# Two-layer transformer trunk with attention mixers, squared-ReLU MLPs and RMS norms

A Trainium2 kernel in Tile, and a series of changes to it. Each change is traced through the code, then its result is given.

The kernel keeps 256 tokens of the residual stream transposed in `xT` and walks one list, `stream`, of weight chunks through two mixers and two MLPs. Each chunk is loaded by DMA into `raw`, split into a high part by ScalarE and a low part by VectorE, and multiplied on TensorE into a two-slot PSUM tag; loads run 7 chunks ahead, the high split 4 and the low split 3. When a block's last chunk is consumed, its `done` function evacuates PSUM, and `Jobs` spreads the remaining work (norms, rotary, softmax) over later chunks as generators that `tick` steps by due time and TensorE budget, or that `need` forces. RMS sums are built by ScalarE squares and VectorE adds in `acc` tiles and reduced over partitions by matmuls against `ones` in `sum_squares`. Tile derives the semaphores from tile accesses, and under `tc.manual_schedule()` the engines follow the order in which the code issues, so slot reuse depends on when each job is stepped.

## The inputs

The reference program's inputs, by name, type and shape:

~~~text
x: float32 [1, 256, 2048]
attn_norm: float32 [2, 2048]
mlp_norm: float32 [2, 2048]
w_up: float32 [2, 2048, 8192]
w_down: float32 [2, 8192, 2048]
ev_w_in: float32 [1, 2048, 4160]
ev_q_norm: float32 [1, 512]
ev_w_uq: float32 [1, 512, 1536]
ev_kv_norm: float32 [1, 512]
ev_w_ukv: float32 [1, 512, 2048]
ev_w_out: float32 [1, 2048, 2048]
od_w_in: float32 [1, 2048, 5888]
od_sinks: float32 [1, 16]
od_w_out: float32 [1, 1536, 2048]
final_norm: float32 [2048]
~~~

## The kernel

This version passes the check below.

~~~python
import math
from contextlib import ExitStack
import numpy as np
import concourse.bass as bass
import concourse.tile as tile
from concourse import mybir
from concourse._compat import with_exitstack
F32 = mybir.dt.float32
F32R = mybir.dt.float32r
AF = mybir.ActivationFunctionType
OP = mybir.AluOpType
X = mybir.AxisListType.X
P = 128
T = 256
D = 2048
KT = D // P
FF = 8192
EPS = 1e-6
BIG = 1e37
RAW_BUFS, HI_BUFS, LO_BUFS = 5, 5, 4
LO_AHEAD = LO_BUFS - 1
HI_AHEAD = HI_BUFS - 1
LOAD_AHEAD = RAW_BUFS + LO_AHEAD - 1
def slopes(n):
    return [float(2.0 ** (-8.0 * (i + 1) / n)) for i in range(n)]
class Jobs:
    def __init__(self, budget):
        self.t, self.budget = 0, budget
        self.jobs, self.done, self.owner = [], set(), {}
    def spawn(self, gen, keys=(), delay=0, pe=0.0):
        job = [gen, self.t + delay, pe]
        self.jobs.append(job)
        for k in keys:
            self.owner[k] = job
    def step(self, job):
        try:
            delay, pe = next(job[0])
            job[1], job[2] = self.t + delay, pe
        except StopIteration:
            self.jobs.remove(job)
    def need(self, key):
        while key not in self.done:
            self.step(self.owner[key])
    def tick(self):
        self.t += 1
        used = 0.0
        for job in list(self.jobs):
            while job in self.jobs and job[1] <= self.t:
                if job[2] and used and used + job[2] > self.budget:
                    break
                used += job[2]
                self.step(job)
    def drain(self):
        while self.jobs:
            self.step(self.jobs[0])
class Block:
    def __init__(self, kind, chunks, mov, done, split=None, pre=None):
        self.kind, self.chunks, self.mov, self.done = kind, chunks, mov, done
        self.split, self.pre = split, pre
        self.total = sum(len(c[1]) for c in chunks)
        self.count, self.ps = 0, None
@with_exitstack
def trunk(ctx, tc, x, attn_norm, mlp_norm, w_up, w_down, ev_w_in, ev_q_norm, ev_w_uq, ev_kv_norm,
          ev_w_ukv, ev_w_out, od_w_in, od_sinks, od_w_out, final_norm, c_misc, c_rope, c_dist, out):
    nc = tc.nc
    wts = ctx.enter_context(tc.tile_pool(name="wts", bufs=1))
    res = ctx.enter_context(tc.tile_pool(name="res", bufs=1))
    tmp = ctx.enter_context(tc.tile_pool(name="tmp", bufs=1))
    psum = ctx.enter_context(tc.tile_pool(name="psum", bufs=1, space=bass.MemoryType.PSUM))
    ctx.enter_context(tc.manual_schedule())
    jobs = Jobs(1.7)
    need = jobs.need
    act = nc.scalar.activation
    tt = nc.vector.tensor_tensor
    stt = nc.vector.scalar_tensor_tensor
    mm = nc.tensor.matmul
    def f32(ap):
        return ap.bitcast(F32)
    def side():
        return psum.tile([P, 2, 512], F32, name="side", bufs=2)
    def temp():
        return tmp.tile([P, 2, T], F32, name="t", bufs=3)
    def split_into(dst, src, scale=1.0):
        act(dst[:, :, 0:T], src, AF.Copy, scale=scale)
        tt(dst[:, :, T:], src, f32(dst[:, :, 0:T]), op=OP.subtract)
    xr = x.rearrange("b (t p) d -> p (b t) d", p=P)
    x_stack = ExitStack()
    xin_pool = x_stack.enter_context(tc.tile_pool(name="xin", bufs=1, reuse_waits="tile"))
    xin = []
    for b in range(8):
        xin.append(xin_pool.tile([P, 2, T], F32, name=f"xin{b}"))
    misc = res.tile([P, 3, P], F32, name="misc")
    nc.scalar.dma_start(misc, c_misc)
    ident, perm, ones = misc[:, 0], misc[:, 1], misc[:, 2]
    NG = 72
    grow = xin_pool.tile([NG, P], F32, name="grow")
    nc.scalar.dma_start(grow[0:32], attn_norm.rearrange("l (k p) -> (l k) p", p=P))
    nc.gpsimd.dma_start(grow[32:64], mlp_norm.rearrange("l (k p) -> (l k) p", p=P))
    nc.gpsimd.dma_start(grow[64:68], ev_q_norm.rearrange("l (k p) -> (l k) p", p=P))
    nc.gpsimd.dma_start(grow[68:72], ev_kv_norm.rearrange("l (k p) -> (l k) p", p=P))
    for b in range(8):
        nc.sync.dma_start(xin[b], xr[:, :, b * T:(b + 1) * T])
    mhalf = res.tile([P, 2], F32, name="mhalf")
    nc.vector.memset(mhalf, -0.5)
    xT = [res.tile([P, 2, T], F32, name=f"xT{b}") for b in range(8)]
    st = {}
    def new_phase():
        st["xs"] = [None] * 8
        st["acc"] = res.tile([P, 2, T], F32, name="acc", bufs=1)
        st["n"] = st.get("n", 0) + 1
    def make_xs(b, g0):
        n, acc, xs_list = st["n"], st["acc"], st["xs"]
        xs = xs_list[b] = res.tile([P, 2, 2 * T], F32R, name=f"xs{b}")
        for j in range(2):
            g = gT[:, g0 + 2 * b + j:g0 + 2 * b + j + 1]
            act(xs[:, j, 0:T], xT[b][:, j], AF.Copy, scale=g)
            stt(xs[:, j, T:], xT[b][:, j], g, f32(xs[:, j, 0:T]), op0=OP.mult, op1=OP.subtract)
        jobs.done.add(("xs", n, b))
        squares(b)
    def squares(b):
        acc = st["acc"]
        if b == 0:
            act(acc, xT[b], AF.Square)
        else:
            t = temp()
            act(t, xT[b], AF.Square)
            st["sq"] = t
            tt(acc, acc, t, op=OP.add)
    def sum_squares(acc, ms, size):
        ps = side()
        for tok in range(2):
            for j in range(2):
                mm(ps[:, 0, tok:tok + 1], acc[:, j, tok * P:(tok + 1) * P], ones[:, 0:1],
                   start=(j == 0), stop=(j == 1))
        nc.vector.tensor_scalar(ms, ps[:, 0, 0:2], 1.0 / size, EPS, op0=OP.mult, op1=OP.add)
    def broadcast(r, rB):
        ps = side()
        for tok in range(2):
            nc.tensor.transpose(ps[:, 0, tok * P:(tok + 1) * P],
                                r[:, tok:tok + 1].to_broadcast([P, P]), ident)
        act(rB, ps[:, 0, 0:T], AF.Copy)
    def norm_job(n, power):
        acc = st["acc"]
        ms = tmp.tile([P, 2], F32, name="ms", bufs=2)
        sum_squares(acc, ms, D)
        r = res.tile([P, 2], F32, name="r", bufs=2)
        if power == 1:
            nc.vector.reciprocal(r, ms)
        else:
            nc.gpsimd.tensor_tensor(r, ms, mhalf, op=OP.pow)
        st["r"] = r
        yield 1, 0.3
        rB = res.tile([P, T], F32, name="rB", bufs=2)
        broadcast(r, rB)
        st["rB"] = rB
        jobs.done.add(("rB", n))
    def start_norm(power):
        n = st["n"]
        jobs.spawn(norm_job(n, power), keys=[("rB", n)], delay=2, pe=0.6)
    def x_job(b, g0, power):
        yield 1, 0
        make_xs(b, g0)
        if b == 7:
            start_norm(power)
    def x_done(b, g0, power):
        if b == 0:
            new_phase()
        jobs.spawn(x_job(b, g0, power), keys=[("xs", st["n"], b)])
        jobs.step(jobs.owner[("xs", st["n"], b)])
    def xs_of(n):
        def mov(kt):
            need(("xs", n, kt // 2))
            return st["xs"][kt // 2][:, kt % 2]
        return mov
    def w_chunks(w, c0, kts, per=4):
        view = w.rearrange("(k p) c -> p k c", p=P)
        res_ = []
        for i in range(0, len(kts), per):
            ks = kts[i:i + per]
            def load(raw, a=ks[0], n=len(ks)):
                nc.sync.dma_start(raw.rearrange("p (k c) -> p k c", c=T)[:, 0:n], view[:, a:a + n, c0:c0 + T])
            res_.append((load, ks))
        return res_
    def evac(ps, dst, scale=None, rB=None):
        t = temp()
        act(t, ps[:, :, T:], AF.Copy, scale=1.0 if scale is None else scale)
        o = dst if rB is None else t
        if scale is None:
            tt(o, ps[:, :, 0:T], t, op=OP.add)
        else:
            stt(o, ps[:, :, 0:T], scale, t, op0=OP.mult, op1=OP.add)
        if rB is not None:
            tt(dst, t, rB[:, None, :].to_broadcast([P, 2, T]), op=OP.mult)
    def scores(pairs, dist, cs, u):
        ps = side()
        for h in range(2):
            n = len(pairs[h])
            for i, (q, k) in enumerate(pairs[h]):
                mm(ps[:, h, 0:P], q[:, 0:P], k[:, 0:P], start=(i == 0), stop=(i == n - 1))
            for i, (q, k) in enumerate(pairs[h]):
                mm(ps[:, h, P:3 * P], q[:, P:T], k, start=(i == 0), stop=(i == n - 1))
        for h in range(2):
            stt(u[:, h], dist, cs[h], ps[:, h, 0:3 * P], op0=OP.mult, op1=OP.add)
    def neg_max(u, nm):
        nc.vector.tensor_reduce(nm[:, 0], u[:, :, 0:P], axis=X, op=OP.max, negate=True)
        nc.vector.tensor_reduce(nm[:, 1], u[:, :, P:], axis=X, op=OP.max, negate=True)
    def exps(u, nm, l):
        for h in range(2):
            act(u[:, h, 0:P], u[:, h, 0:P], AF.Exp, bias=nm[:, 0, h:h + 1], accum_out=l[:, 0, h:h + 1])
            act(u[:, h, P:], u[:, h, P:], AF.Exp, bias=nm[:, 1, h:h + 1], accum_out=l[:, 1, h:h + 1])
    def normalise(u, rl):
        for h in range(2):
            nc.vector.tensor_scalar(u[:, h, 0:P], u[:, h, 0:P], rl[:, 0, h:h + 1], None, op0=OP.mult)
            nc.vector.tensor_scalar(u[:, h, P:], u[:, h, P:], rl[:, 1, h:h + 1], None, op0=OP.mult)
    def transpose_p(u, pT):
        ps = side()
        for h in range(2):
            for i in range(3):
                nc.tensor.transpose(ps[:, h, i * P:(i + 1) * P], u[:, h, i * P:(i + 1) * P], ident)
        act(pT, ps[:, :, 0:3 * P], AF.Copy)
    def att_job(pool, pairs, dist, cs, v, dst, keys, cost, sink=None):
        u = pool.tile([P, 2, 3 * P], F32, name="u", bufs=2)
        nm = pool.tile([P, 2, 2], F32, name="nm", bufs=3)
        l = pool.tile([P, 2, 2], F32, name="l", bufs=3)
        scores(pairs, dist, cs, u)
        neg_max(u, nm)
        if sink is not None:
            nsk = sink.unsqueeze(1).to_broadcast([P, 2, 2])
            tt(nm, nm, nsk, op=OP.min)
            e = pool.tile([P, 2, 2], F32, name="e", bufs=3)
            tt(e, nm, nsk, op=OP.subtract)
        yield 1, 0
        exps(u, nm, l)
        if sink is not None:
            act(e, e, AF.Exp)
        yield 1, 0
        if sink is not None:
            tt(l, l, e, op=OP.add)
        rl = pool.tile([P, 2, 2], F32, name="rl", bufs=3)
        nc.vector.reciprocal(rl, l)
        normalise(u, rl)
        yield 1, 0.7
        pT = pool.tile([P, 2, 3 * P], F32, name="pT", bufs=2)
        transpose_p(u, pT)
        yield 1, 1.3
        ps = side()
        n = dst.shape[1]
        for h in range(2):
            o = ps[:, 0, (h % n) * T:(h % n + 1) * T]
            mm(o, v(h, 0), pT[:, h, 0:T], start=(n == 2 or h == 0), stop=False)
            mm(o[:, P:T], v(h, 1), pT[:, h, T:3 * P], start=False, stop=(n == 2 or h == 1))
        split_into(dst, ps[:, 0, 0:n * T].rearrange("p (n t) -> p n t", t=T))
        for k in keys:
            jobs.done.add(k)
    stream = []
    def add(block):
        for i in range(len(block.chunks)):
            stream.append((block, i))
    def hook(f):
        stream.append((None, f))
    def default_split(raw, hi, lo):
        yield lambda: act(hi, raw, AF.Copy)
        yield lambda: tt(lo, raw, f32(hi), op=OP.subtract)
    def consume(block, i, hi, lo):
        if block.ps is None:
            block.ps = psum.tile([P, 2, 512], F32, name="mm", bufs=2)
        ps = block.ps
        w = P if block.kind == "K" else T
        hi = hi.rearrange("p (k c) -> p k c", c=w)
        lo = lo.rearrange("p (k c) -> p k c", c=w)
        for n, kt in enumerate(block.chunks[i][1]):
            first = block.count == 0
            block.count += 1
            last = block.count == block.total
            m = block.mov(kt)
            if block.kind == "N":
                for tok in range(2):
                    o = ps[:, tok, 0:T]
                    xh, xl = m[:, tok * P:(tok + 1) * P], m[:, T + tok * P:T + (tok + 1) * P]
                    mm(o, xh, hi[:, n], start=first, stop=False)
                    mm(o, xh, lo[:, n], start=False, stop=False)
                    mm(o, xl, hi[:, n], start=False, stop=last)
            else:
                for j in range(1 if block.kind == "K" else 2):
                    c = slice(j * P, (j + 1) * P)
                    if not last:
                        mm(ps[:, j], hi[:, n, c], m, start=first, stop=False)
                    mm(ps[:, j, 0:T], lo[:, n, c], m[:, 0:T], start=False, stop=False)
                    if last:
                        mm(ps[:, j], hi[:, n, c], m, start=False, stop=True)
        if block.count == block.total:
            block.done(ps)
    def even_mixer():
        g_attn, g_mlp = 0, 32
        pool_ctx = ExitStack()
        E = {}
        phase = {}
        def open_pool():
            pool = E["pool"] = pool_ctx.enter_context(tc.tile_pool(name="even", bufs=1, reuse_waits="tile"))
            rope = E["rope"] = pool.tile([P, 2, T], F32, name="rope")
            nc.gpsimd.dma_start(rope, c_rope)
            dist = E["dist"] = pool.tile([P, 2, 3 * P], F32, name="dist")
            nc.gpsimd.dma_start(dist, c_dist[:, 0:2])
            E["kA"] = pool.tile([P, T], F32, name="kA")
            E["kB"] = pool.tile([P, T], F32, name="kB")
            nc.gpsimd.memset(E["kA"][64:128], 0.0)
            nc.gpsimd.memset(E["kB"][0:64], 0.0)
        def qkv():
            return E["pool"].tile([P, 2, T], F32, name="qkv", bufs=8)
        n0 = 1
        mov = xs_of(n0)
        def lat_done(name, b, g0):
            def done(ps):
                need(("rB", n0))
                lat = E[name, b] = qkv()
                evac(ps, lat, rB=st["rB"])
                if b == 0:
                    acc = E[name, "acc"] = E["pool"].tile([P, 2, T], F32, name="lacc", bufs=1)
                    act(acc, lat, AF.Square)
                else:
                    t = temp()
                    act(t, lat, AF.Square)
                    acc = E[name, "acc"]
                    tt(acc, acc, t, op=OP.add)
                    jobs.spawn(lat_job(name, g0), keys=[name], delay=1, pe=0.6)
            return done
        def lat_job(name, g0):
            pool = E["pool"]
            ms = tmp.tile([P, 2], F32, name="ms", bufs=2)
            sum_squares(E[name, "acc"], ms, 512)
            r = tmp.tile([P, 2], F32, name="lr", bufs=2)
            nc.gpsimd.tensor_tensor(r, ms, mhalf, op=OP.pow)
            yield 1, 0.3
            rB = tmp.tile([P, T], F32, name="lrB", bufs=1)
            broadcast(r, rB)
            for b in range(2):
                lat = E[name, b]
                for j in range(2):
                    stt(lat[:, j], lat[:, j], gT[:, g0 + 2 * b + j:g0 + 2 * b + j + 1], rB,
                        op0=OP.mult, op1=OP.mult)
                yield 1, 0
                ls = E[name, "s", b] = pool.tile([P, 2, 2 * T], F32R, name=f"{name}s{b}")
                split_into(ls, lat)
            jobs.done.add(name)
        def lat_mov(name):
            def m(kt):
                need(name)
                return E[name, "s", kt // 2][:, kt % 2]
            return m
        for name, c0, g0 in (("latq", 0, 64), ("latkv", 512, 68)):
            for b in range(2):
                add(Block("T", w_chunks(ev_w_in, c0 + b * T, list(range(KT))), mov,
                          lat_done(name, b, g0), pre=None))
        def kpe_load(a):
            view = ev_w_in.rearrange("(k p) c -> p k c", p=P)
            return lambda raw: nc.sync.dma_start(
                raw.rearrange("p (k c) -> p k c", c=64)[:, 0:8], view[:, a:a + 8, 1024:1088])
        def kpe_split(raw, hi, lo):
            rv = raw[:, 0:512].rearrange("p (k c) -> p k c", c=64)
            hv = hi.rearrange("p (k d c) -> p k d c", d=2, c=64)
            lv = lo.rearrange("p (k d c) -> p k d c", d=2, c=64)
            def f():
                for d in range(2):
                    act(hv[:, :, d], rv, AF.Copy)
            def g():
                for d in range(2):
                    tt(lv[:, :, d], rv, f32(hv[:, :, d]), op=OP.subtract)
            yield f
            yield g
        def rotate(src, n, outs):
            ps = side()
            for j in range(n):
                mm(ps[:, 0, j * T:(j + 1) * T], perm, src[:, j], start=True, stop=True)
            b = temp()
            cosB = E["rope"][:, 0:1].to_broadcast([P, n, T])
            sinB = E["rope"][:, 1:2].to_broadcast([P, n, T])
            tt(b[:, 0:n], ps[:, 0, 0:n * T].rearrange("p (n t) -> p n t", t=T), sinB, op=OP.mult)
            tt(src, src, cosB, op=OP.mult)
            for sl, o in outs:
                tt(o, src[sl], b[sl, 0:n], op=OP.add)
        def kpe_done(ps):
            need(("rB", n0))
            kp = E["pool"].tile([P, 1, T], F32, name="kp")
            t = temp()
            act(t[:, 0], ps[:, 0, T:], AF.Copy)
            tt(t[:, 0], ps[:, 0, 0:T], t[:, 0], op=OP.add)
            tt(kp[:, 0], t[:, 0], st["rB"], op=OP.mult)
            def job():
                rotate(kp, 1, [(slice(0, 64), E["kA"][0:64].unsqueeze(1)),
                               (slice(64, 128), E["kB"][64:128].unsqueeze(1))])
                jobs.done.add("kpe")
                yield 1, 0
            jobs.spawn(job(), keys=["kpe"], delay=1, pe=0.5)
        add(Block("K", [(kpe_load(0), list(range(8))), (kpe_load(8), list(range(8, 16)))], mov, kpe_done,
                  split=kpe_split))
        sc_b, sc_a = 128.0 ** -0.5, 192.0 ** -0.5
        sl8 = slopes(8)
        oT = [None] * 8
        def dst(i):
            if oT[i] is None:
                oT[i] = E["pool"].tile([P, 2, 2 * T], F32R, name=f"oT{i}")
            return oT[i]
        def moba(pr):
            c0 = 1088 + pr * T
            S = {}
            def dq(ps):
                S["q"] = qkv()
                evac(ps, S["q"], scale=sc_b, rB=st["rB"])
            def dk(ps):
                S["k"] = qkv()
                evac(ps, S["k"], rB=st["rB"])
            def dv(ps):
                v = S["v"] = qkv()
                for tok in range(2):
                    act(v[:, tok], ps[:, tok, 0:T], AF.Copy, scale=st["r"][:, tok:tok + 1])
                q, k = S["q"], S["k"]
                i = 4 + pr
                jobs.spawn(att_job(E["pool"], [[(q[:, h], k[:, h])] for h in range(2)], E["dist"][:, 0],
                                   [-sl8[2 * pr + h] for h in range(2)],
                                   lambda h, kb: v[:, kb, h * P:(h + 1) * P], dst(i), [("eo", i)], 1.3),
                           keys=[("eo", i)], delay=0, pe=1.3)
            kk = list(range(KT))
            return [Block("T", w_chunks(ev_w_in, c0, kk), mov, dq),
                    Block("T", w_chunks(ev_w_in, c0 + 1024, kk), mov, dk),
                    Block("N", w_chunks(ev_w_in, c0 + 2048, kk), mov, dv)]
        uq = ev_w_uq.rearrange("(k p) (h c) -> p k h c", p=P, c=192)
        ukv = ev_w_ukv.rearrange("(k p) (h c) -> p k h c", p=P, c=256)
        kl = list(range(4))
        def cut(view, h0, n, a, b):
            def load(raw):
                rv = raw.rearrange("p (k h c) -> p k h c", h=n, c=b - a)
                for h in range(n):
                    nc.sync.dma_start(rv[:, :, h], view[:, :, h0 + h, a:b])
            return [(load, kl)]
        def mla_rope(r):
            def done(ps):
                qp = E["qp", r] = E["pool"].tile([P, 2, T], F32, name="qp", bufs=2)
                evac(ps, qp, scale=sc_a)
                def job():
                    rotate(qp, 2, [(slice(0, 128), qp)])
                    jobs.done.add(("qp", r))
                    yield 1, 0
                jobs.spawn(job(), keys=[("qp", r)], delay=1, pe=0.9)
            return Block("T", cut(uq, 4 * r, 4, 128, 192), lat_mov("latq"), done)
        def mla(pr):
            S = {}
            def dq(ps):
                S["q"] = qkv()
                evac(ps, S["q"], scale=sc_a)
            def dk(ps):
                S["k"] = qkv()
                evac(ps, S["k"])
            def dv(ps):
                v = S["v"] = qkv()
                act(v, ps[:, :, 0:T], AF.Copy)
                need("kpe")
                need(("qp", pr // 2))
                q, k, qp = S["q"], S["k"], E["qp", pr // 2][:, pr % 2]
                jobs.spawn(att_job(E["pool"], [[(q[:, 0], k[:, 0]), (qp, E["kA"])],
                                               [(q[:, 1], k[:, 1]), (qp, E["kB"])]], E["dist"][:, 1],
                                   [-1.0, -1.0], lambda h, kb: v[:, kb, h * P:(h + 1) * P],
                                   dst(pr), [("eo", pr)], 2.6),
                           keys=[("eo", pr)], delay=0, pe=2.6)
            return [Block("T", cut(uq, 2 * pr, 2, 0, 128), lat_mov("latq"), dq),
                    Block("T", cut(ukv, 2 * pr, 2, 0, 128), lat_mov("latkv"), dk),
                    Block("N", cut(ukv, 2 * pr, 2, 128, 256), lat_mov("latkv"), dv)]
        B = [b for pr in range(4) for b in moba(pr)]
        A = [mla(pr) for pr in range(4)]
        A = [mla_rope(0)] + A[0] + A[1] + [mla_rope(1)] + A[2] + A[3]
        for i, b in enumerate(B):
            add(b)
            if 1 <= i < 11 and A:
                add(A.pop(0))
                if i >= 7 and A:
                    add(A.pop(0))
        assert not A
        def o_mov(kt):
            need(("eo", kt // 2))
            return oT[kt // 2][:, kt % 2]
        out_proj(ev_w_out, lambda c0: w_chunks(ev_w_out, c0, list(range(KT))), o_mov, g_mlp)
        return open_pool, pool_ctx.close
    def out_proj(w, chunks, mov, g0):
        def done(b):
            def f(ps):
                tt(xT[b], ps[:, :, 0:T], xT[b], op=OP.add)
                tt(xT[b], ps[:, :, T:], xT[b], op=OP.add)
                x_done(b, g0, 1)
            return f
        blocks = [Block("T", chunks(b * T), mov, done(b)) for b in range(8)]
        n = len(blocks[0].chunks)
        for b in blocks[0:2]:
            stream.extend((b, i) for i in range(n - 1))
        for b in blocks[0:2]:
            stream.append((b, n - 1))
        for b in blocks[2:]:
            add(b)
    def odd_mixer():
        g_mlp = 48
        n0 = 3
        pool_ctx = ExitStack()
        E = {}
        mov = xs_of(n0)
        kk = list(range(KT))
        def open_pool():
            pool = E["pool"] = pool_ctx.enter_context(tc.tile_pool(name="odd", bufs=1, reuse_waits="tile"))
            dist = E["dist"] = pool.tile([P, 4, 3 * P], F32, name="odist")
            nc.gpsimd.dma_start(dist, c_dist[:, 2:6])
            sk = E["sk"] = pool.tile([P, 16], F32, name="sk")
            nc.gpsimd.dma_start(sk, od_sinks.to_broadcast([P, 16]))
            nsk = E["nsk"] = pool.tile([P, 16], F32, name="nsk")
            nc.vector.tensor_scalar(nsk, sk, -1.0, None, op0=OP.mult)
            for name, sl in (("kA", slice(64, 128)), ("kB", slice(0, 64))):
                E[name] = pool.tile([P, T], F32, name="o" + name)
                nc.gpsimd.memset(E[name][sl], 0.0)
            for name, sl in (("vA", slice(64, 128)), ("vB", slice(0, 64))):
                E[name] = pool.tile([P, 2, P], F32, name="o" + name)
                nc.gpsimd.memset(E[name][:, :, sl], 0.0)
        oC = [None] * 2
        oD = [None] * 8
        def kv_done(ps):
            need(("rB", n0))
            kv = E["pool"].tile([P, 2, T], F32, name="kv")
            evac(ps, kv, rB=st["rB"])
            def job():
                nc.vector.tensor_copy(E["kA"][0:64], kv[0:64, 0])
                nc.vector.tensor_copy(E["kB"][64:128], kv[64:128, 0])
                s = side()
                for tok in range(2):
                    nc.tensor.transpose(s[:, 0, tok * P:(tok + 1) * P], kv[:, 1, tok * P:(tok + 1) * P], ident)
                sv = s[:, 0, 0:T].rearrange("p (t c) -> p t c", c=P)
                act(E["vA"][:, :, 0:64], sv[:, :, 0:64], AF.Copy)
                act(E["vB"][:, :, 64:128], sv[:, :, 64:128], AF.Copy)
                jobs.done.add("skv")
                yield 1, 0
            jobs.spawn(job(), keys=["skv"], delay=1, pe=0.3)
        add(Block("T", w_chunks(od_w_in, 5632, kk), mov, kv_done))
        sl16 = slopes(16)
        def swa(i):
            view = od_w_in.rearrange("(k p) c -> p k c", p=P)
            chunks = []
            for a in range(0, KT, 4):
                def load(raw, a=a):
                    rv = raw.rearrange("p (k v c) -> p k v c", v=2, c=P)
                    for v in range(2):
                        c0 = 4608 + 512 * v + P * i
                        nc.sync.dma_start(rv[:, :, v], view[:, a:a + 4, c0:c0 + P])
                chunks.append((load, kk[a:a + 4]))
            def split(raw, hi, lo):
                rv = raw.rearrange("p (k v h c) -> p k v h c", k=4, v=2, h=2)
                hv = hi.rearrange("p (k h v c) -> p k h v c", k=4, v=2, h=2)
                lv = lo.rearrange("p (k h v c) -> p k h v c", k=4, v=2, h=2)
                def f():
                    for h in range(2):
                        act(hv[:, :, h], rv[:, :, :, h], AF.Copy)
                def g():
                    for h in range(2):
                        tt(lv[:, :, h], rv[:, :, :, h], f32(hv[:, :, h]), op=OP.subtract)
                yield f
                yield g
            def done(ps):
                need(("rB", n0))
                q = E["pool"].tile([P, 2, T], F32, name="qd", bufs=4)
                evac(ps, q, scale=0.125, rB=st["rB"])
                need("skv")
                for h in range(2):
                    j = 2 * i + h
                    oD[j] = E["pool"].tile([P, 1, 2 * T], F32R, name=f"oD{j}")
                    vs = (E["vA"], E["vB"])
                    jobs.spawn(att_job(E["pool"], [[(q[:, h], E["kA"])], [(q[:, h], E["kB"])]],
                                       E["dist"][:, 0], [-sl16[j], -sl16[j + 8]],
                                       lambda hh, kb: vs[hh][:, kb], oD[j], [("od", j)], 1.3,
                                       sink=E["nsk"][:, j::8]),
                               keys=[("od", j)], pe=1.3)
            return Block("T", chunks, mov, done, split=split)
        for i in range(4):
            add(swa(i))
        sl12 = slopes(12)
        sc = 128.0 ** -0.5
        def dil(sp):
            S = {"n": 0}
            blocks = []
            def tile_(name, shape, bufs):
                return E["pool"].tile(shape, F32, name=name, bufs=bufs)
            def dq(g):
                def done(ps):
                    if g == 0:
                        S["mg"] = tile_("mg", [P, 2, 2, 3], 2)
                    S["q", g] = tile_("dqk", [P, 2, T], 4)
                    evac(ps, S["q", g], scale=sc, rB=st["rB"])
                return done
            def dk(g):
                def done(ps):
                    k = S["k", g] = tile_("dqk", [P, 2, T], 4)
                    evac(ps, k, rB=st["rB"])
                    jobs.spawn(score_job(g), keys=[("ds", sp, g)], pe=1.3)
                    if g == 2:
                        jobs.spawn(soft_job(), keys=[("dp", sp)], delay=2)
                return done
            def score_job(g):
                u = S["u", g] = tile_("du", [P, 2, 3 * P], 5)
                q, k, mg = S["q", g], S["k", g], S["mg"]
                scores([[(q[:, h], k[:, h])] for h in range(2)], E["dist"][:, 1 + g],
                       [-sl12[4 * g + 2 * sp + h] for h in range(2)], u)
                nc.vector.tensor_reduce(mg[:, 0, :, g], u[:, :, 0:P], axis=X, op=OP.max)
                nc.vector.tensor_reduce(mg[:, 1, :, g], u[:, :, P:], axis=X, op=OP.max)
                jobs.done.add(("ds", sp, g))
                yield 1, 0
            def soft_job():
                for g in range(3):
                    need(("ds", sp, g))
                mg = S["mg"]
                nm = tile_("dnm", [P, 2, 2], 2)
                nc.vector.tensor_reduce(nm, mg, axis=X, op=OP.max, negate=True)
                lg = tile_("dlg", [P, 2, 2, 3], 2)
                for g in range(3):
                    exps(S["u", g], nm, lg[:, :, :, g])
                    yield 1, 0
                l = tile_("dl", [P, 2, 2], 2)
                nc.vector.tensor_reduce(l, lg, axis=X, op=OP.add)
                rl = tile_("drl", [P, 2, 2], 2)
                nc.vector.reciprocal(rl, l)
                for g in range(3):
                    normalise(S["u", g], rl)
                    yield 1, 0.7
                    pT = S["pT", g] = tile_("dpT", [P, 2, 3 * P], 3)
                    transpose_p(S["u", g], pT)
                jobs.done.add(("dp", sp))
            def dv(g):
                def done(ps):
                    v = S["v", g] = tile_("qd", [P, 2, T], 4)
                    for tok in range(2):
                        act(v[:, tok], ps[:, tok, 0:T], AF.Copy, scale=st["r"][:, tok:tok + 1])
                    if g == 2:
                        jobs.spawn(pv_job(), keys=[("oc", sp)], delay=0, pe=2.6)
                return done
            def pv_job():
                need(("dp", sp))
                ps = side()
                o = ps[:, 0].rearrange("p (h t) -> p h t", t=T)
                for h in range(2):
                    for g in range(3):
                        v, pT = S["v", g], S["pT", g]
                        mm(o[:, h], v[:, 0, h * P:(h + 1) * P], pT[:, h, 0:T], start=(g == 0), stop=False)
                        mm(o[:, h, P:T], v[:, 1, h * P:(h + 1) * P], pT[:, h, T:3 * P],
                           start=False, stop=(g == 2))
                oC[sp] = E["pool"].tile([P, 2, 2 * T], F32R, name=f"oC{sp}")
                split_into(oC[sp], o)
                jobs.done.add(("oc", sp))
                yield 1, 0
            for g in range(3):
                c0 = (4 * g + 2 * sp) * P
                blocks.append(Block("T", w_chunks(od_w_in, c0, kk), mov, dq(g)))
                blocks.append(Block("T", w_chunks(od_w_in, 1536 + c0, kk), mov, dk(g)))
            for g in range(3):
                c0 = (4 * g + 2 * sp) * P
                blocks.append(Block("N", w_chunks(od_w_in, 3072 + c0, kk), mov, dv(g)))
            return blocks
        for sp in range(2):
            for b in dil(sp):
                add(b)
        def o_chunks(c0):
            res_ = []
            for a in (0, 4):
                def load(raw, a=a):
                    rv = raw.rearrange("p (k c) -> p k c", c=T)
                    for v in range(2):
                        r0 = 512 + 512 * v + 64 * a
                        nc.sync.dma_start(rv[64 * v:64 * v + 64],
                                          od_w_out[r0:r0 + 256].rearrange("(k p) c -> p k c", p=64)[:, :, c0:c0 + T])
                res_.append((load, [4 + a + i for i in range(4)]))
            return res_ + w_chunks(od_w_out, c0, list(range(4)))
        def o_mov(kt):
            if kt < 4:
                need(("oc", kt // 2))
                return oC[kt // 2][:, kt % 2]
            need(("od", kt - 4))
            return oD[kt - 4][:, 0]
        out_proj(od_w_out, o_chunks, o_mov, g_mlp)
        return open_pool, pool_ctx.close
    def mlp(layer, last):
        n0 = 2 + 2 * layer
        mov = xs_of(n0)
        g_next = 16
        pool_ctx = ExitStack()
        E = {}
        def open_pool():
            E["pool"] = pool_ctx.enter_context(tc.tile_pool(name=f"mlp{layer}", bufs=1, reuse_waits="tile"))
            if last:
                fn = E["fn"] = E["pool"].tile([P, D], F32, name="fn")
                nc.gpsimd.dma_start(fn, final_norm.unsqueeze(0).to_broadcast([P, D]))
        NGRP = 2
        W = FF // NGRP
        nb = W // T
        hs = {}
        up, down = w_up[layer], w_down[layer]
        def up_done(grp, b):
            def f(ps):
                r = E["pool"].tile([P, 2, T], F32, name="hr", bufs=3)
                t = temp()
                act(t, ps[:, :, T:], AF.Copy)
                tt(t, ps[:, :, 0:T], t, op=OP.add)
                stt(r, t, 0.0, t, op0=OP.max, op1=OP.mult)
                def job():
                    h = hs[grp, b] = E["pool"].tile([P, 2, 2 * T], F32R, name=f"h{b}")
                    split_into(h, r)
                    jobs.done.add(("h", layer, grp, b))
                    yield 1, 0
                jobs.spawn(job(), keys=[("h", layer, grp, b)], delay=1)
            return f
        def down_done(grp, b):
            def f(ps):
                need(("rB", n0))
                t = temp()
                act(t, ps[:, :, T:], AF.Copy)
                tt(t, ps[:, :, 0:T], t, op=OP.add)
                rB = E.setdefault("rB", st["rB"])
                tt(t, t, rB[:, None, :].to_broadcast([P, 2, T]), op=OP.mult)
                tt(xT[b], xT[b], t, op=OP.add)
                if grp == NGRP - 1:
                    if last:
                        final_block(E, b)
                    else:
                        x_done(b, g_next, 2)
            return f
        for grp in range(NGRP):
            for b in range(nb):
                add(Block("T", w_chunks(up, grp * W + b * T, list(range(KT))), mov, up_done(grp, b)))
            def h_mov(kt, grp=grp):
                need(("h", layer, grp, kt // 2))
                return hs[grp, kt // 2][:, kt % 2]
            wd = down[grp * W:(grp + 1) * W]
            for b in range(8):
                add(Block("T", w_chunks(wd, b * T, list(range(W // P))), h_mov, down_done(grp, b)))
        return open_pool, pool_ctx.close
    def final_block(E, b):
        if b == 0:
            new_phase()
            st["o"] = []
        def job():
            yield 1, 0.5
            squares(b)
            ps = side()
            o = res.tile([P, 2, T], F32, name=f"xs{b}")
            st["o"].append(o)
            pv = ps[:, 0].rearrange("p (t c) -> p t c", c=T)
            for tok in range(2):
                for j in range(2):
                    nc.tensor.transpose(pv[:, tok, j * P:(j + 1) * P], xT[b][:, j, tok * P:(tok + 1) * P], ident)
            fn = E["fn"][:, b * T:(b + 1) * T]
            tt(o, pv, fn[:, None, :].to_broadcast([P, 2, T]), op=OP.mult)
            if b == 7:
                finish()
        jobs.spawn(job())
        jobs.step(jobs.jobs[-1])
    def finish():
        ms = tmp.tile([P, 2], F32, name="ms", bufs=2)
        sum_squares(st["acc"], ms, D)
        r = res.tile([P, 2], F32, name="r", bufs=2)
        nc.gpsimd.tensor_tensor(r, ms, mhalf, op=OP.pow)
        o = st["o"]
        ov = out.rearrange("b (t p) d -> p (b t) d", p=P)
        for b in range(8):
            for tok in range(2):
                s = o[b][:, tok]
                if b % 3 == 2:
                    act(s, s, AF.Copy, scale=r[:, tok:tok + 1])
                else:
                    nc.vector.tensor_scalar(s, s, r[:, tok:tok + 1], None, op0=OP.mult)
            (nc.sync if b % 2 == 0 else nc.scalar).dma_start(ov[:, :, b * T:(b + 1) * T], o[b])
    phases = []
    for f in (even_mixer, lambda: mlp(0, False), odd_mixer, lambda: mlp(1, True)):
        a = len(stream)
        opened, closed = f()
        phases.append((a, opened, closed))
    starts = {a: i for i, (a, _, _) in enumerate(phases)}
    total = len(stream)
    raws, his, los, splits = {}, {}, {}, {}
    def load(i):
        if i < total:
            block, c = stream[i]
            raws[i] = wts.tile([P, 1024], F32, name="raw", bufs=RAW_BUFS)
            block.chunks[c][0](raws[i])
    def split_hi(i):
        if i < total:
            his[i] = wts.tile([P, 1024], F32R, name="hi", bufs=HI_BUFS)
            los[i] = wts.tile([P, 1024], F32R, name="lo", bufs=LO_BUFS) if False else None
            splits[i] = None
            block, _ = stream[i]
            raw, hi = raws[i], his[i]
            if block.split is None:
                act(hi, raw, AF.Copy)
            else:
                los[i] = None
                it = block.split(raw, hi, hi)
                next(it)()
    def split_lo(i):
        if i < total:
            lo = los[i] = wts.tile([P, 1024], F32R, name="lo", bufs=LO_BUFS)
            block, _ = stream[i]
            raw, hi = raws.pop(i), his[i]
            if block.split is None:
                tt(lo, raw, f32(hi), op=OP.subtract)
            else:
                it = block.split(raw, hi, lo)
                next(it)
                next(it)()
    ps = side()
    nc.tensor.transpose(ps[:, 0, 0:NG], grow, ident[0:NG, 0:NG])
    gT = res.tile([P, NG], F32, name="gT")
    nc.vector.tensor_copy(gT, ps[:, 0, 0:NG])
    new_phase()
    for i in range(RAW_BUFS):
        load(i)
    for b in range(8):
        ps = side()
        pv = ps[:, 0].rearrange("p (j t) -> p j t", t=T)
        for j in range(2):
            for tok in range(2):
                nc.tensor.transpose(pv[:, j, tok * P:(tok + 1) * P], xin[b][:, tok, j * P:(j + 1) * P], ident)
        nc.vector.tensor_copy(xT[b], pv)
        make_xs(b, 0)
        if b < HI_AHEAD:
            split_hi(b)
        if b < LO_AHEAD:
            split_lo(b)
    start_norm(2)
    x_stack.close()
    for i in range(RAW_BUFS, LOAD_AHEAD):
        load(i)
    for i in range(total):
        if i in starts:
            p = starts[i]
            if p:
                phases[p - 1][2]()
            phases[p][1]()
        load(i + LOAD_AHEAD)
        split_hi(i + HI_AHEAD)
        split_lo(i + LO_AHEAD)
        block, c = stream[i]
        consume(block, c, his.pop(i), los.pop(i))
        jobs.tick()
    jobs.drain()
    phases[-1][2]()
_INS = ["x", "attn_norm", "mlp_norm", "w_up", "w_down", "ev_w_in", "ev_q_norm", "ev_w_uq", "ev_kv_norm",
        "ev_w_ukv", "ev_w_out", "od_w_in", "od_sinks", "od_w_out", "final_norm"]
_LAYERED = {"ev_w_in", "ev_w_uq", "ev_w_ukv", "ev_w_out", "od_w_in", "od_w_out"}
def _constants():
    misc = np.zeros((P, 3, P), np.float32)
    misc[:, 0] = np.eye(P)
    misc[:, 1] = np.eye(P)[np.arange(P) ^ 32]
    misc[:, 2] = 1.0
    half = 32
    inv = np.float32(10000.0) ** (-np.arange(half, dtype=np.float32) / np.float32(half))
    ang = np.arange(T, dtype=np.float32)[None, :] * inv.astype(np.float32)[:, None]
    cos, sin = np.cos(ang), np.sin(ang)
    rope = np.stack([np.concatenate([cos] * 4), np.concatenate([-sin, sin] * 2)], 1).astype(np.float32)
    q, k = np.arange(P)[:, None], np.arange(P)[None, :]
    d = np.concatenate([q - k, P + q - k, q - k], 1)
    ok = [d >= 0, d >= 0, (d >= 0) & (d < 128), (d >= 0) & (d <= 128),
          (d >= 0) & (d % 4 == 0), (d >= 0) & (d % 16 == 0)]
    val = [d, 0 * d, d, d, d, d]
    dist = np.stack([np.where(o, v, BIG) for o, v in zip(ok, val)], 1).astype(np.float32)
    return {"c_misc": misc, "c_rope": np.ascontiguousarray(rope), "c_dist": np.ascontiguousarray(dist)}
def kernel(**inputs):
    import concourse.bacc as bacc
    from concourse.bass_utils import run_bass_kernel_spmd
    nc = bacc.Bacc("TRN2", target_bir_lowering=False, num_devices=1)
    arrays, args = {}, []
    consts = _constants()
    for name in _INS + list(consts):
        a = np.ascontiguousarray(inputs[name] if name in inputs else consts[name])
        if name in _LAYERED:
            a = a[0]
        arrays[name] = a
        args.append(nc.dram_tensor(name, a.shape, mybir.dt.from_np(a.dtype), kind="ExternalInput").ap())
    o = nc.dram_tensor("out", (1, T, D), F32, kind="ExternalOutput").ap()
    with tile.TileContext(nc) as tc:
        trunk(tc, *args, o)
    r = run_bass_kernel_spmd(nc, [arrays], core_ids=[0])
    return r.results[0]["out"]
~~~

## The check

Each version is built for the chip and then run in the instruction-level simulator with its race detector on. The run must end, and the outputs must be finite and agree with the reference within bounds. A version can fail by a data race (a PSUM bank conflict among them), a semaphore race, a deadlock, NaN or inf, wrong values, a read of memory that it has not written, or a refusal by the build. The simulator fills memory that was never written with NaN and refuses most reads of bytes that still belong to an earlier tile. Tile gives a tile its slot at its first write; tiles of one tag take their slots in the order in which the code first writes them, while other ready work may be reordered; a deadlock over slots is found when the kernel is built.

## Change 1, to the kernel above

~~~diff
--- before.py
+++ after.py
@@ -42,7 +42,6 @@
         while key not in self.done:
             self.step(self.owner[key])
     def tick(self):
-        self.t += 1
         used = 0.0
         for job in list(self.jobs):
             while job in self.jobs and job[1] <= self.t:
@@ -50,6 +49,7 @@
                     break
                 used += job[2]
                 self.step(job)
+        self.t += 1
     def drain(self):
         while self.jobs:
             self.step(self.jobs[0])
@@ -124,8 +124,9 @@
         else:
             t = temp()
             act(t, xT[b], AF.Square)
-            st["sq"] = t
             tt(acc, acc, t, op=OP.add)
+            if b == 7:
+                tt(acc[:, 0], acc[:, 0], acc[:, 1], op=OP.add)
     def sum_squares(acc, ms, size):
         ps = side()
         for tok in range(2):
@@ -322,7 +323,8 @@
                     act(t, lat, AF.Square)
                     acc = E[name, "acc"]
                     tt(acc, acc, t, op=OP.add)
-                    jobs.spawn(lat_job(name, g0), keys=[name], delay=1, pe=0.6)
+                    tt(acc[:, 0], acc[:, 0], acc[:, 1], op=OP.add)
+                    jobs.spawn(lat_job(name, g0), keys=[name], delay=2, pe=0.6)
             return done
         def lat_job(name, g0):
             pool = E["pool"]
@@ -390,7 +392,7 @@
                                (slice(64, 128), E["kB"][64:128].unsqueeze(1))])
                 jobs.done.add("kpe")
                 yield 1, 0
-            jobs.spawn(job(), keys=["kpe"], delay=1, pe=0.5)
+            jobs.spawn(job(), keys=["kpe"], delay=2, pe=0.5)
         add(Block("K", [(kpe_load(0), list(range(8))), (kpe_load(8), list(range(8, 16)))], mov, kpe_done,
                   split=kpe_split))
         sc_b, sc_a = 128.0 ** -0.5, 192.0 ** -0.5
@@ -418,7 +420,7 @@
                 jobs.spawn(att_job(E["pool"], [[(q[:, h], k[:, h])] for h in range(2)], E["dist"][:, 0],
                                    [-sl8[2 * pr + h] for h in range(2)],
                                    lambda h, kb: v[:, kb, h * P:(h + 1) * P], dst(i), [("eo", i)], 1.3),
-                           keys=[("eo", i)], delay=0, pe=1.3)
+                           keys=[("eo", i)], delay=1, pe=1.3)
             kk = list(range(KT))
             return [Block("T", w_chunks(ev_w_in, c0, kk), mov, dq),
                     Block("T", w_chunks(ev_w_in, c0 + 1024, kk), mov, dk),
@@ -570,7 +572,7 @@
                                        E["dist"][:, 0], [-sl16[j], -sl16[j + 8]],
                                        lambda hh, kb: vs[hh][:, kb], oD[j], [("od", j)], 1.3,
                                        sink=E["nsk"][:, j::8]),
-                               keys=[("od", j)], pe=1.3)
+                               keys=[("od", j)], delay=2, pe=1.3)
             return Block("T", chunks, mov, done, split=split)
         for i in range(4):
             add(swa(i))
@@ -592,9 +594,9 @@
                 def done(ps):
                     k = S["k", g] = tile_("dqk", [P, 2, T], 4)
                     evac(ps, k, rB=st["rB"])
-                    jobs.spawn(score_job(g), keys=[("ds", sp, g)], pe=1.3)
+                    jobs.spawn(score_job(g), keys=[("ds", sp, g)], delay=2, pe=1.3)
                     if g == 2:
-                        jobs.spawn(soft_job(), keys=[("dp", sp)], delay=2)
+                        jobs.spawn(soft_job(), keys=[("dp", sp)], delay=3)
                 return done
             def score_job(g):
                 u = S["u", g] = tile_("du", [P, 2, 3 * P], 5)
@@ -631,7 +633,7 @@
                     for tok in range(2):
                         act(v[:, tok], ps[:, tok, 0:T], AF.Copy, scale=st["r"][:, tok:tok + 1])
                     if g == 2:
-                        jobs.spawn(pv_job(), keys=[("oc", sp)], delay=0, pe=2.6)
+                        jobs.spawn(pv_job(), keys=[("oc", sp)], delay=1, pe=2.6)
                 return done
             def pv_job():
                 need(("dp", sp))
@@ -737,7 +739,7 @@
             new_phase()
             st["o"] = []
         def job():
-            yield 1, 0.5
+            yield 2, 0.5
             squares(b)
             ps = side()
             o = res.tile([P, 2, T], F32, name=f"xs{b}")
~~~

The change moves `self.t += 1` to the end of `tick`, raises several job delays, drops `st["sq"]`, and adds `acc[:, 1]` into `acc[:, 0]` after the last square in `squares` and `lat_done`. Two things are to be checked: whether `sum_squares` counts every squared element exactly once, and whether every delayed job still issues its reads before the code writes tiles that reuse their slots.

In `squares`, `acc[:, 0]` collects the squares of one half of the channels (sum S0) and `acc[:, 1]` those of the other half (S1). At `b == 7` the new add makes half 0 equal to S0 + S1 and leaves S1 in half 1; `lat_done` does the same for each latent. `sum_squares` still runs `for j in range(2)` with `start=(j == 0)`, so each column of `ps` receives S0 + S1 and then S1 again. `norm_job`, `lat_job` and `finish` all divide S0 + 2·S1 by the full channel count. With equal halves that mean is 1.5 times the true one.

A job spawned in `consume` with delay d now falls due d ticks later. `lat_job` for `latq`, spawned at chunk 7, reads its `lacc` at tick 9, before chunk 11 writes the next one. Counted from the odd mixer's first chunk, the first `score_job` runs at tick 32, and the `dqk` slots it frees are next wanted at chunk 39.

The fifth `u` is written at tick 18, ahead of the third's transposes at 19, and waits, but those transposes need nothing that VectorE does after that write. The slots hold, but every norm scale is too small: the final output alone is multiplied by about 0.82, and the errors of the earlier norms come on top.

Verdict: it gives wrong values.

Result: the version gave wrong values.

~~~text
output 0 (1, 256, 2048): relative error 2.384e-01 (under 2e-2 is asked for); farthest at (0, 41, 380): 0.719769299030304 for 2.3023054599761963
~~~

## Change 2, to the kernel above

~~~diff
--- before.py
+++ after.py
@@ -50,6 +50,7 @@
                     break
                 used += job[2]
                 self.step(job)
+        self.t += 1
     def drain(self):
         while self.jobs:
             self.step(self.jobs[0])
@@ -124,8 +125,9 @@
         else:
             t = temp()
             act(t, xT[b], AF.Square)
-            st["sq"] = t
             tt(acc, acc, t, op=OP.add)
+            if b == 7:
+                tt(acc[:, 0], acc[:, 0], acc[:, 1], op=OP.add)
     def sum_squares(acc, ms, size):
         ps = side()
         for tok in range(2):
~~~

The change adds a second `self.t += 1` at the end of `tick`, drops `st["sq"]`, and makes `squares` add `acc[:, 1]` into `acc[:, 0]` when `b == 7`. Two things are to be checked: whether jobs released on the faster clock still find their inputs and tile slots available, and whether the matmuls in `sum_squares` count each half of `acc` exactly once.

The clock reads 2k when chunk k is consumed and 2k + 1 while that tick steps jobs. A spawn from `consume` with delay 0 or 1 is due in that tick, and one with delay 2 in the next tick, at 2k + 3; a `yield 1` inside a tick also falls to the next tick. Both spacings are those of a single increment per tick. Only `start_norm` called by `x_job` inside a tick moves: due at 2k + 3, its `norm_job` starts one tick sooner. It is spawned after `make_xs` for `b == 7`, so its `acc` has been written, and reading sooner frees slots sooner. Inputs and slots hold.

`squares` leaves S0 in `acc[:, 0]` and S1 in `acc[:, 1]` until `b == 7`, where the new `tt` stores S0 + S1 in half 0 and keeps S1 in half 1. `sum_squares` still accumulates j = 0 and j = 1 into one column, which gives S0 + 2·S1.

`lat_done` does not fold, so the latents are counted once. `norm_job` in all four phases and `finish` take a mean square about 1.5 times too large, so the norm scales shrink to about 0.82, or 0.67 where `reciprocal` is used. The output is wrong.

Verdict: it gives wrong values.

Result: the version gave wrong values.

~~~text
output 0 (1, 256, 2048): relative error 2.424e-01 (under 2e-2 is asked for); farthest at (0, 186, 1829): -0.580280601978302 for -2.078890800476074
~~~

## Change 3, to the kernel above

~~~diff
--- before.py
+++ after.py
@@ -115,7 +115,7 @@
             g = gT[:, g0 + 2 * b + j:g0 + 2 * b + j + 1]
             act(xs[:, j, 0:T], xT[b][:, j], AF.Copy, scale=g)
             stt(xs[:, j, T:], xT[b][:, j], g, f32(xs[:, j, 0:T]), op0=OP.mult, op1=OP.subtract)
-        jobs.done.add(("xs", n, b))
+        jobs.done.add(("xs", st["n"], b))
         squares(b)
     def squares(b):
         acc = st["acc"]
@@ -124,14 +124,13 @@
         else:
             t = temp()
             act(t, xT[b], AF.Square)
-            st["sq"] = t
             tt(acc, acc, t, op=OP.add)
+            if b == 7:
+                tt(acc[:, 0], acc[:, 0], acc[:, 1], op=OP.add)
     def sum_squares(acc, ms, size):
         ps = side()
         for tok in range(2):
-            for j in range(2):
-                mm(ps[:, 0, tok:tok + 1], acc[:, j, tok * P:(tok + 1) * P], ones[:, 0:1],
-                   start=(j == 0), stop=(j == 1))
+            mm(ps[:, 0, tok:tok + 1], acc[:, 0, tok * P:(tok + 1) * P], ones[:, 0:1], start=True, stop=True)
         nc.vector.tensor_scalar(ms, ps[:, 0, 0:2], 1.0 / size, EPS, op0=OP.mult, op1=OP.add)
     def broadcast(r, rB):
         ps = side()
~~~

The change folds `acc[:, 1]` into `acc[:, 0]` in `squares` at `b == 7`, reduces `sum_squares` to one matmul per `tok` on `acc[:, 0]`, and builds the `"xs"` key from `st["n"]`. Two things are to be checked: whether each accumulator passed to `sum_squares` by `norm_job`, `lat_job` and `finish` holds its full sum in half 0, and whether `st["n"]` matches the phase that `need` awaits.

`sum_squares` now reads only `acc[:, 0]`, and it has three callers. `norm_job` and `finish` pass `st["acc"]`, which `squares` fills for b = 0 to 7; at `b == 7` the new `tt` adds half 1 into half 0 before either caller runs. Those two sums are complete.

`lat_job` passes `E[name, "acc"]`, which `lat_done` fills by itself: `act(acc, lat, AF.Square)` for block 0 and `tt(acc, acc, t, op=OP.add)` for block 1. No line folds that tile. Half 0 holds latent channels 0–127 and 256–383, and half 1 holds 128–255 and 384–511. The single matmul per `tok` drops the second set, yet `ms` still divides by 512. With equal halves the mean square is half its value, and `r` comes out √2 too large for both `latq` and `latkv`.

The key change alters nothing. `make_xs` sets `n` from `st["n"]` on entry, and `new_phase` is not called between that line and `jobs.done.add`, so `need` finds the same key.

The latents enter the `mla` queries, keys and values about 1.41 times too large, which doubles the `q` by `k` part of those scores, scales the `qp` part by 1.41 and gives wrong values.

Verdict: it gives wrong values.

Result: the version gave wrong values.

~~~text
output 0 (1, 256, 2048): relative error 4.506e-01 (under 2e-2 is asked for); farthest at (0, 186, 1853): 2.512298583984375 for -0.9078003764152527
~~~

## Change 4, to the kernel above

~~~diff
--- before.py
+++ after.py
@@ -42,7 +42,6 @@
         while key not in self.done:
             self.step(self.owner[key])
     def tick(self):
-        self.t += 1
         used = 0.0
         for job in list(self.jobs):
             while job in self.jobs and job[1] <= self.t:
@@ -50,6 +49,7 @@
                     break
                 used += job[2]
                 self.step(job)
+        self.t += 1
     def drain(self):
         while self.jobs:
             self.step(self.jobs[0])
@@ -124,14 +124,13 @@
         else:
             t = temp()
             act(t, xT[b], AF.Square)
-            st["sq"] = t
             tt(acc, acc, t, op=OP.add)
+            if b == 7:
+                tt(acc[:, 0], acc[:, 0], acc[:, 1], op=OP.add)
     def sum_squares(acc, ms, size):
         ps = side()
         for tok in range(2):
-            for j in range(2):
-                mm(ps[:, 0, tok:tok + 1], acc[:, j, tok * P:(tok + 1) * P], ones[:, 0:1],
-                   start=(j == 0), stop=(j == 1))
+            mm(ps[:, 0, tok:tok + 1], acc[:, 0, tok * P:(tok + 1) * P], ones[:, 0:1], start=True, stop=True)
         nc.vector.tensor_scalar(ms, ps[:, 0, 0:2], 1.0 / size, EPS, op0=OP.mult, op1=OP.add)
     def broadcast(r, rB):
         ps = side()
@@ -322,7 +321,8 @@
                     act(t, lat, AF.Square)
                     acc = E[name, "acc"]
                     tt(acc, acc, t, op=OP.add)
-                    jobs.spawn(lat_job(name, g0), keys=[name], delay=1, pe=0.6)
+                    tt(acc[:, 0], acc[:, 0], acc[:, 1], op=OP.add)
+                    jobs.spawn(lat_job(name, g0), keys=[name], delay=2, pe=0.6)
             return done
         def lat_job(name, g0):
             pool = E["pool"]
@@ -390,7 +390,7 @@
                                (slice(64, 128), E["kB"][64:128].unsqueeze(1))])
                 jobs.done.add("kpe")
                 yield 1, 0
-            jobs.spawn(job(), keys=["kpe"], delay=1, pe=0.5)
+            jobs.spawn(job(), keys=["kpe"], delay=2, pe=0.5)
         add(Block("K", [(kpe_load(0), list(range(8))), (kpe_load(8), list(range(8, 16)))], mov, kpe_done,
                   split=kpe_split))
         sc_b, sc_a = 128.0 ** -0.5, 192.0 ** -0.5
@@ -418,7 +418,7 @@
                 jobs.spawn(att_job(E["pool"], [[(q[:, h], k[:, h])] for h in range(2)], E["dist"][:, 0],
                                    [-sl8[2 * pr + h] for h in range(2)],
                                    lambda h, kb: v[:, kb, h * P:(h + 1) * P], dst(i), [("eo", i)], 1.3),
-                           keys=[("eo", i)], delay=0, pe=1.3)
+                           keys=[("eo", i)], delay=1, pe=1.3)
             kk = list(range(KT))
             return [Block("T", w_chunks(ev_w_in, c0, kk), mov, dq),
                     Block("T", w_chunks(ev_w_in, c0 + 1024, kk), mov, dk),
@@ -440,7 +440,7 @@
                     rotate(qp, 2, [(slice(0, 128), qp)])
                     jobs.done.add(("qp", r))
                     yield 1, 0
-                jobs.spawn(job(), keys=[("qp", r)], delay=1, pe=0.9)
+                jobs.spawn(job(), keys=[("qp", r)], delay=2, pe=0.9)
             return Block("T", cut(uq, 4 * r, 4, 128, 192), lat_mov("latq"), done)
         def mla(pr):
             S = {}
@@ -460,7 +460,7 @@
                                                [(q[:, 1], k[:, 1]), (qp, E["kB"])]], E["dist"][:, 1],
                                    [-1.0, -1.0], lambda h, kb: v[:, kb, h * P:(h + 1) * P],
                                    dst(pr), [("eo", pr)], 2.6),
-                           keys=[("eo", pr)], delay=0, pe=2.6)
+                           keys=[("eo", pr)], delay=1, pe=2.6)
             return [Block("T", cut(uq, 2 * pr, 2, 0, 128), lat_mov("latq"), dq),
                     Block("T", cut(ukv, 2 * pr, 2, 0, 128), lat_mov("latkv"), dk),
                     Block("N", cut(ukv, 2 * pr, 2, 128, 256), lat_mov("latkv"), dv)]
@@ -532,7 +532,7 @@
                 act(E["vB"][:, :, 64:128], sv[:, :, 64:128], AF.Copy)
                 jobs.done.add("skv")
                 yield 1, 0
-            jobs.spawn(job(), keys=["skv"], delay=1, pe=0.3)
+            jobs.spawn(job(), keys=["skv"], delay=2, pe=0.3)
         add(Block("T", w_chunks(od_w_in, 5632, kk), mov, kv_done))
         sl16 = slopes(16)
         def swa(i):
@@ -570,7 +570,7 @@
                                        E["dist"][:, 0], [-sl16[j], -sl16[j + 8]],
                                        lambda hh, kb: vs[hh][:, kb], oD[j], [("od", j)], 1.3,
                                        sink=E["nsk"][:, j::8]),
-                               keys=[("od", j)], pe=1.3)
+                               keys=[("od", j)], delay=2, pe=1.3)
             return Block("T", chunks, mov, done, split=split)
         for i in range(4):
             add(swa(i))
@@ -592,9 +592,9 @@
                 def done(ps):
                     k = S["k", g] = tile_("dqk", [P, 2, T], 4)
                     evac(ps, k, rB=st["rB"])
-                    jobs.spawn(score_job(g), keys=[("ds", sp, g)], pe=1.3)
+                    jobs.spawn(score_job(g), keys=[("ds", sp, g)], delay=2, pe=1.3)
                     if g == 2:
-                        jobs.spawn(soft_job(), keys=[("dp", sp)], delay=2)
+                        jobs.spawn(soft_job(), keys=[("dp", sp)], delay=3)
                 return done
             def score_job(g):
                 u = S["u", g] = tile_("du", [P, 2, 3 * P], 5)
@@ -631,7 +631,7 @@
                     for tok in range(2):
                         act(v[:, tok], ps[:, tok, 0:T], AF.Copy, scale=st["r"][:, tok:tok + 1])
                     if g == 2:
-                        jobs.spawn(pv_job(), keys=[("oc", sp)], delay=0, pe=2.6)
+                        jobs.spawn(pv_job(), keys=[("oc", sp)], delay=1, pe=2.6)
                 return done
             def pv_job():
                 need(("dp", sp))
@@ -737,7 +737,7 @@
             new_phase()
             st["o"] = []
         def job():
-            yield 1, 0.5
+            yield 2, 0.5
             squares(b)
             ps = side()
             o = res.tile([P, 2, T], F32, name=f"xs{b}")
~~~

The change folds `acc[:, 1]` into `acc[:, 0]` in `squares` and `lat_done`, has `sum_squares` read only `acc[:, 0]`, moves `self.t += 1` to the end of `tick`, and lengthens job delays. Two things are to be checked: whether every accumulator reaching `sum_squares` has been folded exactly once, and whether delayed jobs issue their reads before later writes need the slots of `qkv`, `u`, `qd` and `dqk`.

`st["acc"]` is filled by `squares` for b = 0 to 7 and folded once, at `b == 7`, before `start_norm` or `finish` is called. Each latent accumulator is folded in the `else` branch of `lat_done`, which runs once per name, before `lat_job` is spawned. `sum_squares` then reads half 0 with one matmul per column. The second `start=True` clears written-bits and not data, as the Trainium skill's PSUM page states, so column 0 survives. Each sum is counted once.

A job spawned in `consume` with delay d falls due d ticks later. `lat_job` for `latq` reads `lacc` at tick 9; chunk 11 writes the next one. Stepping the even mixer's jobs tick by tick leaves at most 5 `qkv` tiles live at any write, for 8 slots.

Count chunks from the odd mixer's start. `qd` takes four queries by chunk 19, all scored by tick 26, and is next written at 47. `dqk` is read by the first `score_job` at tick 32 and reused at 39. The fifth `u` is written at tick 18, ahead of the third's transposes at 19; before them TensorE needs only chunk 19, whose `hi` and `lo` were issued at 15 and 16. The third's `normalise` stands ahead of that write on VectorE, so the write waits, but no circle forms; the eighth, at 26 before the sixth's transposes at 27, waits in the same way.

Verdict: it passes the check.

Result: the version passed the check.

## Change 5, on top of change 4

~~~diff
--- before.py
+++ after.py
@@ -570,7 +570,7 @@
                                        E["dist"][:, 0], [-sl16[j], -sl16[j + 8]],
                                        lambda hh, kb: vs[hh][:, kb], oD[j], [("od", j)], 1.3,
                                        sink=E["nsk"][:, j::8]),
-                               keys=[("od", j)], delay=2, pe=1.3)
+                               keys=[("od", j)], pe=1.3)
             return Block("T", chunks, mov, done, split=split)
         for i in range(4):
             add(swa(i))
@@ -592,9 +592,9 @@
                 def done(ps):
                     k = S["k", g] = tile_("dqk", [P, 2, T], 4)
                     evac(ps, k, rB=st["rB"])
-                    jobs.spawn(score_job(g), keys=[("ds", sp, g)], delay=2, pe=1.3)
+                    jobs.spawn(score_job(g), keys=[("ds", sp, g)], pe=1.3)
                     if g == 2:
-                        jobs.spawn(soft_job(), keys=[("dp", sp)], delay=3)
+                        jobs.spawn(soft_job(), keys=[("dp", sp)], delay=2)
                 return done
             def score_job(g):
                 u = S["u", g] = tile_("du", [P, 2, 3 * P], 5)
~~~

The change removes the delay of two from the `swa` attention jobs and from `score_job`, and shortens the delay of `soft_job` from three to two. Two things are to be checked: whether the two `att_job` generators of each `swa` block release their `u` and `qd` slots before later writes claim them, and whether `soft_job` uses `mg` and `du` only after all three `score_job` runs.

Count chunks from the odd mixer's start: the `swa` blocks end at 7, 11, 15 and 19. The budget of 1.7 admits one `scores` of 1.3 per tick, so the eight jobs score at ticks 7, 8, 14, 15, 16, 22, 23 and 24. `qd` has 4 slots for the four queries and is next written by a value block at 47. `u` has 2 slots. The third and fourth `u` follow the transposes of the first two, at 10 and 12. The fifth is written at tick 16 while the third is transposed at 17.

That write on VectorE waits one step. The third's `normalise` stands ahead of it on VectorE, and chunk 17 has its `hi` and `lo` from steps 13 and 14, so TensorE reaches the transposes and frees the slot. The eighth `u` at 24 waits on the sixth's transposes at 25 in the same way.

`soft_job` opens with `need(("ds", sp, g))` for all three g, and `score_job` adds that key after writing `du` and `mg`. For the first `sp` the scores run at 30, 35 and 43, and `soft_job` at 45. `du` has 5 slots: the sixth tile comes at 79, after the first was transposed at 49.

Verdict: it passes the check.

Result: the version passed the check.

## Change 6, on top of change 4

~~~diff
--- before.py
+++ after.py
@@ -124,13 +124,14 @@
         else:
             t = temp()
             act(t, xT[b], AF.Square)
+            st["sq"] = t
             tt(acc, acc, t, op=OP.add)
-            if b == 7:
-                tt(acc[:, 0], acc[:, 0], acc[:, 1], op=OP.add)
     def sum_squares(acc, ms, size):
         ps = side()
         for tok in range(2):
-            mm(ps[:, 0, tok:tok + 1], acc[:, 0, tok * P:(tok + 1) * P], ones[:, 0:1], start=True, stop=True)
+            for j in range(2):
+                mm(ps[:, 0, tok:tok + 1], acc[:, j, tok * P:(tok + 1) * P], ones[:, 0:1],
+                   start=(j == 0), stop=(j == 1))
         nc.vector.tensor_scalar(ms, ps[:, 0, 0:2], 1.0 / size, EPS, op0=OP.mult, op1=OP.add)
     def broadcast(r, rB):
         ps = side()
~~~

The change removes the fold of `acc[:, 1]` into `acc[:, 0]` from `squares`, restores the two accumulating matmuls per `tok` in `sum_squares`, and restores `st["sq"]`. Two things are to be checked: whether the `ps` columns for both values of `tok` accumulate correctly under their `start` and `stop` flags, and whether `lat_done` leaves `E[name, "acc"]` in a form that `sum_squares` counts exactly once.

For each `tok`, `sum_squares` issues j = 0 with `start=True` and j = 1 with `stop=True` into one column, back to back. The `tok == 1` start clears the bank's written-bits, but column 0 is complete by then and its data stays, since that flag clears bits and not data. `squares` no longer folds, so for `norm_job` and `finish` half 0 holds S0, half 1 holds S1, and the column receives S0 + S1. This place is right.

`lat_done` is untouched by the diff. For b = 1 it still runs `tt(acc[:, 0], acc[:, 0], acc[:, 1], op=OP.add)` before it spawns `lat_job`. Half 0 then holds S0 + S1 and half 1 still holds S1. The restored pair of matmuls adds both halves and yields S0 + 2·S1, which `ms` divides by 512.

With equal halves the latent mean square is 1.5 times too large and `r` is about 0.82 of its value, for `latq` and `latkv` alike. Scores formed from the scaled latent queries and keys shrink to about two thirds and the values to 0.82, so the even mixer's attention output is wrong and the error travels to the result.

Verdict: it gives wrong values.

Result: the version gave wrong values.

~~~text
output 0 (1, 256, 2048): relative error 2.154e-01 (under 2e-2 is asked for); farthest at (0, 41, 380): 0.28002819418907166 for 2.3023054599761963
~~~
